# A change to a kernel

A Trainium2 kernel in Tile. Each change is traced through the code before it is run; then its result is given, and at the end why.

## The inputs

From the reference program:

~~~python
D_MODEL = 1024
BATCH = 1
SEQ = 512
DEPTH = 1
DEC_BATCH = 8
DEC_SEQ = 8
PAST_LEN = 4096
PAGE_SIZE = 128
SSM_INNER = D_MODEL
SSM_HEAD_DIM = 64
SSM_HEADS = SSM_INNER // SSM_HEAD_DIM
SSM_GROUPS = 2
SSM_STATE = 128
SSM_CONV = 4
SSM_CHUNK = 64
SSM_CONV_DIM = SSM_INNER + 2 * SSM_GROUPS * SSM_STATE
ML_HEADS = 4
ML_V_DIM = D_MODEL // ML_HEADS
ML_QK_DIM = ML_V_DIM // 2
ML_INNER = ML_HEADS * ML_V_DIM
ML_QK_WIDTH = ML_HEADS * ML_QK_DIM
ML_CHUNK = 64
MIX_WIDTH = SSM_INNER + ML_INNER
IN_WIDTH = SSM_INNER + SSM_CONV_DIM + SSM_HEADS + 2 * ML_QK_WIDTH + ML_INNER + 2 * ML_HEADS + ML_INNER
N_MEM = 256
X_HEADS = 4
X_HEAD_DIM = D_MODEL // X_HEADS
X_WIDTH = X_HEADS * X_HEAD_DIM
FFN_HIDDEN = ((8 * D_MODEL + 3 * 256 - 1) // (3 * 256)) * 256
EPS = 1e-6
kernel_name = 'hymba_ssd_mlstm_memxattn_step'
~~~

The reference program's inputs, by name, type and shape:

~~~text
x_prompt: float32 [1, 512, 1024]
x_sample: float32 [8, 8, 1024]
mem_prompt: float32 [1, 256, 1024]
state_ssm: float32 [1, 8, 16, 64, 128]
state_conv: float32 [1, 8, 3, 1536]
state_mlstm_c: float32 [1, 8, 4, 128, 256]
state_mlstm_n: float32 [1, 8, 4, 128]
state_mlstm_m: float32 [1, 8, 4]
cache_mem_k: float32 [1, 8, 256, 4, 256]
cache_mem_v: float32 [1, 8, 256, 4, 256]
g_pre_mix: float32 [1, 1024]
w_in: float32 [1, 1024, 5656]
conv_w: float32 [1, 4, 1536]
conv_b: float32 [1, 1536]
dt_bias: float32 [1, 16]
a_log: float32 [1, 16]
d_skip: float32 [1, 16]
g_ssm_out: float32 [1, 1024]
b_igate: float32 [1, 4]
b_fgate: float32 [1, 4]
g_mlstm_out: float32 [1, 1024]
w_out: float32 [1, 2048, 1024]
g_post_mix: float32 [1, 1024]
g_mem: float32 [1, 1024]
w_mem_k: float32 [1, 1024, 1024]
w_mem_v: float32 [1, 1024, 1024]
g_pre_x: float32 [1, 1024]
w_xq: float32 [1, 1024, 1024]
w_xo: float32 [1, 1024, 1024]
g_post_x: float32 [1, 1024]
g_pre_ffn: float32 [1, 1024]
w_gate: float32 [1, 1024, 2816]
w_up: float32 [1, 1024, 2816]
w_down: float32 [1, 2816, 1024]
g_post_ffn: float32 [1, 1024]
~~~

## The kernel

This version passes the check below. Parts that the changes do not touch are left out, as marked.

~~~python
from contextlib import ExitStack
import ml_dtypes
import numpy as np
import concourse.bacc as bacc
import concourse.bass as bass
import concourse.tile as tile
from concourse import mybir
from concourse.bass_utils import run_bass_kernel_spmd
F32 = mybir.dt.float32
F32R = mybir.dt.float32r
BF16 = mybir.dt.bfloat16
AF = mybir.ActivationFunctionType
# ... lines 13 to 15 left out
P = 128
# ... lines 17 to 93 left out
def build(nc, tc, ctx, I, O):
    V, A, G, S, TE = nc.vector, nc.scalar, nc.gpsimd, nc.sync, nc.tensor
    mm = TE.matmul
    cp = ctx.enter_context(tc.tile_pool(name="const", bufs=1))
    wp = ctx.enter_context(tc.tile_pool(name="weights", bufs=1))
# ... lines 99 to 102 left out
    spb = ExitStack()
# ... lines 104 to 131 left out
    def hi_lo(pool=None):
        hi = (pool or wp).tile([P, 1024], F32R, name="whi", tag="whi", bufs=NWX if pool else 3)
        if pool:
            pool.tile([P, 32], F32, name="shift", tag="shift")
        return hi, (pool or wp).tile([P, 1024], F32R, name="wlo", tag="wlo", bufs=NWX if pool else 3)
    def split_w(src, n=1024, cut=CUT, acc=False, pool=None, to=None, raw=None, piece=None, behind=None, after=None):
        if raw is None:
            raw = wp.tile([P, 1024], F32, name="raw", tag="raw", bufs=2)
        loads.append(S.dma_start(raw[:, :n], src))
        if to:
            with tc.issue_after(after.ins) if after else ExitStack():
                A.copy(to[0], raw[:, :n])
            with tc.issue_after(behind.ins) if behind else ExitStack():
                for a in range(0, n, piece or n):
                    b = a + (piece or n)
                    wlows.append(V.tensor_tensor(to[1][:, a:b], raw[:, a:b], to[0][:, a:b].bitcast(F32), op=ALU.subtract))
            return to
        hi, lo = hi_lo(pool)
        casts.append(A.copy(hi[:, :n], raw[:, :n]))
        for e, a, b in ((V, 0, cut), (G, cut, n)):
# ... lines 152 to 154 left out
            elif b > a:
                e.tensor_tensor(lo[:, a:b], raw[:, a:b], hi[:, a:b].bitcast(F32), op=ALU.subtract)
        return hi, lo
    def split(hi, lo, src, eng=None, cast=None):
        c = (cast or A.copy)(hi, src)
        (eng or V).tensor_tensor(lo, src, hi.bitcast(F32), op=ALU.subtract)
        return c
    products = []
    def gemm(ps, units, xh, xl, t0, n, k0=0, k1=None, order=None, late=0):
        tiles = [(hi[:, j * P:(j + 1) * P], lo[:, j * P:(j + 1) * P]) for hi, lo, nk in units for j in range(nk)]
        order = order or range(len(tiles))
        for i, k in list(enumerate(order))[k0:k1]:
# ... lines 167 to 182 left out
    def rstd_cols(ssq, chunks, name, d=1024.0, alloc=None):
        nch = len(chunks)
        ps = (alloc or BP)("ps_ss")
        for j in range(nch):
            for i, t_ in enumerate(ssq):
# ... lines 188 to 190 left out
    def turn_sums(ps, c0, ssq, chunks, out):
        for c, (t0, _) in enumerate(chunks):
# ... lines 193 to 214 left out
        V.tensor_tensor(a, y, y, op=ALU.mult)
        V.scalar_tensor_tensor(a, a, -0.5, v, op0=ALU.mult, op1=ALU.mult)
        rops.append(V.scalar_tensor_tensor(r, a, 1.5, y, op0=ALU.add, op1=ALU.mult))
        return r
    def rstd_rows(rc, chunks, out, alloc=None, copy=None):
        for c0 in range(0, len(chunks), 3):
# ... lines 221 to 224 left out
            for j, (t0, n) in enumerate(part):
# ... lines 226 to 232 left out
    def add_sq(pool, ssq, src, j, w=T, eng=None, t0=0, q=None):
# ... lines 234 to 240 left out
    def load_mem(hl, raw):
        for k in range(KT):
            A.activation(hl[:, 0, k, :], raw[:, k, :], AF.Copy, scale=PAR("g_mem", k))
            V.scalar_tensor_tensor(hl[:, 1, k, :], raw[:, k, :], PAR("g_mem", k), hl[:, 0, k, :].bitcast(F32),
                                   op0=ALU.mult, op1=ALU.subtract)
    stv = ExitStack()
# ... lines 247 to 262 left out
    st = ExitStack()
# ... lines 264 to 267 left out
    for _ in range(NWARM):
        mm(psw[:, 0:256], wz[:, 0:128], wz, start=True, stop=True, skip_group_check=True)
    S.dma_start(par, I["par"])
    wl = [wp.tile([P, 1024], F32R, name="wlo", tag="wlo", bufs=3) for _ in range(2)]
    RT = {k: wp.tile([P, 3], F32, name=k + "_r", tag=k + "_r") for k in ("px0", "p30", "px1", "p31")}
    wi = [(wp.tile([P, 1024], F32R, name="whi", tag="whi", bufs=3), lo) for lo in wl]
    raws = [wp.tile([P, 1024], F32, name="raw", tag="raw", bufs=2) for _ in range(2)]
    for k in range(KT):
# ... lines 276 to 287 left out
        for t0, n in ([(0, T)] if k else HALVES):
            ts_ = slice(t0, t0 + n)
            uhk = A.activation(uh[:, k, ts_], xraw[:, k, ts_], AF.Copy, scale=PAR("g_pre", k))
            ulk = V.scalar_tensor_tensor(ul[:, k, ts_], xraw[:, k, ts_], PAR("g_pre", k), uh[:, k, ts_].bitcast(F32),
                                         op0=ALU.mult, op1=ALU.subtract)
        if k % 2 == 0:
            for i in range(2):
                with tc.issue_after(uhk.ins), tc.issue_after(ulk.ins):
                    split(wi[i][0][:, c], wi[i][1][:, c], raws[i][:, c], cast=None if k or i else lambda *_: None)
# ... lines 297 to 299 left out
    ps0 = [[GP("ps_in")[:, :n] for _, n in HALVES], [GP("ps_in")[:, :256], MP("ps_in")[:, :320]]]
# ... lines 301 to 308 left out
    with tc.issue_after(uhk.ins), tc.issue_after(ulk.ins):
        w2 = split_w(I["win"][3], cut=1024, raw=sp.tile([P, 1024], F32, name="raw2"))
# ... lines 311 to 315 left out
    ps0.append([MP("ps_in")[:, :n] for _, n in HALVES])
    gemm(ps0[2][0], [(*w2, KT)], U, UL, 0, 256)
    stop = gemm(ps0[2][1], [(*w2, KT)], U, UL, 256, 320, 0, NSS)
    with tc.issue_after(stop.ins), tc.high_priority(offset=300):
# ... lines 320 to 331 left out
    with tc.issue_after(stop.ins), tc.high_priority(offset=300):
# ... lines 333 to 336 left out
    def fetch(i, cut=CUT):
        with tc.issue_after(pows[0].ins), tc.issue_after(rops[0].ins):
            with ExitStack() as after:
# ... lines 340 to 342 left out
    def in_tile(i, evac, cut=CUT):
# ... lines 344 to 349 left out
        else:
# ... lines 351 to 355 left out
            with tc.issue_after(behind[i].ins) if i in behind else ExitStack():
# ... lines 357 to 359 left out
    V.tensor_scalar(ghalf, ghalf, 0.5, None, op0=ALU.mult)
    stb = ExitStack()
# ... lines 362 to 368 left out
    stgp = ExitStack()
# ... lines 370 to 376 left out
    def gate_tile():
# ... lines 378 to 380 left out
        h3, l3 = [w.rearrange("p (k c) -> p k c", c=P) for w in (hi, lo)]
        V.tensor_copy(h3[:, :, 64:104], l3[:, :, 0:40])
# ... lines 383 to 393 left out
    st = ExitStack()
# ... lines 395 to 399 left out
    def conv_tile(j, dst):
# ... lines 401 to 408 left out
        with ExitStack() as after:
# ... lines 410 to 456 left out
    V.tensor_scalar(pl, e1, L1P[9], None, op0=ALU.mult)
    for k in range(8, -1, -1):
        V.scalar_tensor_tensor(pl, pl, L1P[k], e1, op0=ALU.add, op1=ALU.mult)
    V.scalar_tensor_tensor(pl, x36, 0.0, pl, op0=ALU.max, op1=ALU.add)
# ... lines 461 to 463 left out
    V.tensor_tensor_scan(cum, rmask, la, 0.0, op0=ALU.mult, op1=ALU.add)
    r4 = slice(32, 36)
    r1 = row("r1", 100)
    with tc.issue_after(pows[0].ins):
        G.memset(r1, 0.0)
    A.copy(r1[0:16, :], cum[0:16, :])
    A.copy(r1[32:48, :], pl[0:16, :])
    i2, mrw, mp = row("i2"), row("mrw", tag="xg"), row("mp", tag="pl")
    l2, gpr = row("l2", tag="e1"), row("gpr", tag="rmask")
    G.tensor_copy(l2[r4, :], la[r4, :])
    G.memset(l2[r4, TP:T:8], NEG)
# ... lines 475 to 478 left out
    V.tensor_tensor_scan(mrw[r4, :], l2[r4, :], i2[r4, :], 0.0, op0=ALU.add, op1=ALU.max)
# ... lines 480 to 484 left out
    V.tensor_tensor(sx[r4, :], cum[r4, :], mrw[r4, :], op=ALU.subtract)
    sx_done = V.tensor_tensor(sx[r4, :], sx[r4, :], mp[r4, :], op=ALU.add)
    V.tensor_tensor(gpr[r4, :], ig[r4, :], cum[r4, :], op=ALU.subtract)
    V.tensor_tensor(gpr[r4, :], gpr[r4, :], mp[r4, :], op=ALU.subtract)
    r2 = row("r2", 4, tag="i2")
    A.copy(r1[64:68, :], gpr[r4, :])
    A.copy(r1[96:100, :], sx[r4, :])
    A.copy(r2, mrw[r4, :])
    V.tensor_copy(cdup, cum[0:16, TP:T].unsqueeze(1).to_broadcast([16, 2, TS]))
    A.copy(mrow, r2[:, TP:T])
    btt, d1t = row("btt", 48, BF16, tag="ig"), row("d1t", 48, tag="e1")
    for st_, src, n in ((cumst, cum[0:16, :], 16), (sxst, sx[r4, :], 4)):
# ... lines 497 to 501 left out
        with tc.issue_after(sx_done.ins):
            V.tensor_tensor(d1, src, bt, op=ALU.subtract)
        V.tensor_copy(bt, d1)
        A.copy(st_[32:32 + n, :], bt)
        V.tensor_tensor(d1, d1, bt, op=ALU.subtract)
        A.copy(st_[64:64 + n, :], d1)
    with tc.issue_after(products[140].ins), tc.high_priority(offset=1000):
        psc = MP("ps_ct")
        for c in range(4):
            TE.transpose(psc[:, c * 104:c * 104 + 100], r1[:, c * P:(c + 1) * P], ident[0:100, 0:100])
            TE.transpose(psc[:, c * 104 + 100:c * 104 + 104], r2[:, c * P:(c + 1) * P], ident[0:4, 0:4])
        A.copy(CT[:, 0:4, :], psc[:, 0:416].rearrange("p (c k) -> p c k", c=4))
        psc = MP("ps_ct2")
        TE.transpose(psc[:TS, 0:100], r1[:, TP:T], ident[0:100, 0:100])
        TE.transpose(psc[:TS, 100:104], r2[:, TP:T], ident[0:4, 0:4])
# ... lines 517 to 520 left out
        V.tensor_tensor(wend[:, 0:4, :], en[:, :, 0:16], CT[:, 0:4, 0:16], op=ALU.subtract)
# ... lines 522 to 526 left out
        V.tensor_tensor(wend[:TS, 4, :], pse[:TS, 0:16], CT[:TS, 4, 0:16], op=ALU.subtract)
# ... lines 528 to 535 left out
    S.dma_start(O["mo"][:, 0:1], r2[:, 511:512])
    S.dma_start(O["mo"][:, 1:9], r2[:, 519:576:8])
    stgp.close()
    y = xs
    st = ExitStack()
# ... lines 541 to 617 left out
    def stacks(pool, a, b, hb, nb=1):
# ... lines 619 to 624 left out
        V.tensor_tensor(sa_[l, :], a[r, :], sa_[r, :].bitcast(F32), op=ALU.subtract)
        A.copy(sb_[r, :], b[r, :])
        V.tensor_tensor(sb_[o, :], b[r, :], sb_[r, :].bitcast(F32), op=ALU.subtract)
        A.copy(sb_[l, :], b[r, :])
        return sa_, sb_
    st2 = ExitStack()
# ... lines 631 to 658 left out
    for g in range(2):
# ... lines 660 to 666 left out
        V.tensor_tensor(lm, pb3[:TS], CT[:TS, 4, 8 * g:8 * g + 8].unsqueeze(2).to_broadcast([TS, 8, TS]), op=ALU.subtract)
# ... lines 668 to 687 left out
    for b in range(4):
        hns = [sd.tile([P, 16, 64], F32, name="h0", tag="t4", bufs=4) for _ in range(2)]
# ... lines 690 to 697 left out
        for hb in range(2):
# ... lines 699 to 701 left out
            with tc.issue_after(mults[7].ins) if b == 2 else ExitStack():
# ... lines 703 to 728 left out
    def gemm_tok(src, xh_, xl_, chunks, evac, cut=CUT, units=None):
        units = units or [split_w(src[:, i, :], cut=cut) for i in range(2)]
        ps = GP("ps_v")
        for c, (t0, n) in enumerate(chunks):
# ... lines 733 to 742 left out
    def values(g):
        units, banks = {}, {}
        def unit(u):
            units[u] = split_w(I["wv"][g][:, u, :], cut=1024)
# ... lines 747 to 752 left out
        def products(u, c, first, last):
# ... lines 754 to 770 left out
            if n == TS:
                o = vts[:TS, 2 * g:2 * g + 2, 0:256]
                with tc.issue_after(exps[13].ins) if g else ExitStack():
# ... lines 774 to 778 left out
        for u in range(4):
            with tc.issue_after(added[0].ins) if g == 0 and u < 2 else ExitStack():
# ... lines 781 to 793 left out
    st = ExitStack()
    mp_ = st.enter_context(tc.tile_pool(name="mlp", bufs=1, reuse_waits="tile"))
    def head_norm(num, ex, n4, pool, jk):
        ss = pool.tile([P, n4], F32, name="hn_ss", tag="hn_ss", bufs=2)
        for c in range(n4):
            A.activation(jk, num[:, c, 0:256], AF.Square, accum_out=ss[:, c:c + 1])
        d = pool.tile([P, n4], F32, name="hn_d", tag="hn_d", bufs=2)
        den = num[:, :, 256:257].rearrange("p c o -> p (c o)")
        V.scalar_tensor_tensor(d, den, -1.0, den, op0=ALU.mult, op1=ALU.max)
        V.tensor_tensor(d, d, ex, op=ALU.max)
        V.reciprocal(d, d)
        v = pool.tile([P, n4], F32, name="hn_v", tag="hn_v", bufs=2)
        yy = pool.tile([P, n4], F32, name="hn_y", tag="hn_y", bufs=2)
        a = pool.tile([P, n4], F32, name="hn_a", tag="hn_a", bufs=2)
        V.tensor_tensor(v, d, d, op=ALU.mult)
        V.tensor_tensor(v, v, ss, op=ALU.mult)
        V.tensor_scalar(v, v, 1.0 / 256.0, EPS, op0=ALU.mult, op1=ALU.add)
        G.tensor_tensor(yy, v, C32("nhalf")[:, :n4], op=ALU.pow)
        V.tensor_tensor(a, yy, yy, op=ALU.mult)
        V.scalar_tensor_tensor(a, a, -0.5, v, op0=ALU.mult, op1=ALU.mult)
        V.scalar_tensor_tensor(a, a, 1.5, yy, op0=ALU.add, op1=ALU.mult)
        V.tensor_tensor(a, a, d, op=ALU.mult)
        return a
    for h in range(4):
        q, k = qk[:, h, :], qk[:, 4 + h, :]
        psb = MP("ps_d")
        mm(psb, sel[:68, h:h + 1].to_broadcast([68, P]), sxst[:, 0:TP], start=True, stop=True)
        qs = mp_.tile([P, 384], F32, name="qs", tag="qs", bufs=2)
        A.activation(qs, psb[:, P:TP], AF.Exp)
        G.tensor_tensor(qs, qs, q[:, P:TP], op=ALU.mult)
        dm = mp_.tile([P, 512], F32, name="dm", tag="dm", bufs=2)
        for c in range(4):
            V.scalar_tensor_tensor(dm[:, c * P:(c + 1) * P], psb[:, c * P:(c + 1) * P], CT[:, c, 64 + h:65 + h],
                                   C16("maskp"), op0=ALU.add, op1=ALU.add)
        A.activation(dm, dm, AF.Exp)
        pss = MP("ps_s")
        for c in range(4):
            mm(pss[:, c * P:(c + 1) * P], k[:, c * P:(c + 1) * P], q[:, c * P:(c + 1) * P], start=True, stop=True,
               skip_group_check=True)
        V.tensor_tensor(dm, dm, pss, op=ALU.mult)
        psk = MP("ps_k")
        for c in range(4):
            TE.transpose(psk[:, c * P:(c + 1) * P], k[:, c * P:(c + 1) * P], ident)
        kw = mp_.tile([P, 4, P], F32, name="kw", tag="kw", bufs=2)
        V.tensor_tensor(kw, psk.rearrange("p (c k) -> p c k", c=4), wendm[:, 0:4, h:h + 1].to_broadcast([P, 4, P]),
                        op=ALU.mult)
        num = mp_.tile([P, 4, 257], F32, name="num", tag="num", bufs=2)
        for c in range(4):
            psn = MP("ps_n")
            mm(psn[:, 0:257], dm[:, c * P:(c + 1) * P], vt[c][:, h, 0:257], start=True, stop=c == 0)
            if c:
                mm(psn[:, 0:257], qs[:, (c - 1) * P:c * P], cprev[:, 0:257], start=False, stop=True)
            V.tensor_copy(num[:, c, :], psn[:, 0:257])
            psc = MP("ps_c")
            mm(psc[:, 0:257], kw[:, c, :], vt[c][:, h, 0:257], start=True, stop=True)
            cn = mp_.tile([P, 258], F32, name="cst_", tag="cst_", bufs=4)
            if c == 0:
                A.copy(cn[:, 0:257], psc[:, 0:257])
            else:
                V.scalar_tensor_tensor(cn[:, 0:257], cprev[:, 0:257], scalem[:, c, h:h + 1], psc[:, 0:257],
                                       op0=ALU.mult, op1=ALU.add)
            cprev = cn
        f = head_norm(num, expnm[:, :, h:h + 1].rearrange("p c o -> p (c o)"), 4, mp_,
# ... lines 857 to 863 stand in the diff
                ht = TE.transpose(pst[:, c * P:(c + 1) * P], num[:, c, dv * P:(dv + 1) * P], ident)
            htc = A.copy(qk[:, 4 * dv + h, 0:TP], pst)
    st2 = ExitStack()
    ms = st2.enter_context(tc.tile_pool(name="mls", bufs=1, side="right", reuse_waits="tile"))
    psb = BP("ps_ds")
    pb3 = psb[:, 0:256].rearrange("p (h t) -> p h t", h=4)
    for h in range(4):
        mm(psb[:, h * TS:(h + 1) * TS], sel[:68, h:h + 1].to_broadcast([68, P]), sxst[:, TP:T], start=h == 0, stop=h == 3,
           skip_group_check=True)
    es = vt4_[:, 4128:4384].rearrange("p (h t) -> p h t", h=4)
    A.activation(es, pb3, AF.Exp)
    masks4 = C16("masks")[:TS, :].unsqueeze(1).to_broadcast([TS, 4, TS])
    ds_ = ms.tile([TS, 4, TS], F32, name="ds_")
    V.tensor_tensor(ds_, pb3[:TS], CT[:TS, 4, 64:68].unsqueeze(2).to_broadcast([TS, 4, TS]), op=ALU.add)
    G.tensor_tensor(ds_, ds_, masks4, op=ALU.add)
    A.activation(ds_, ds_, AF.Exp)
    pss = BP("ps_ss")
    for h in range(4):
        mm(pss[:TS, h * TS:(h + 1) * TS], qk[:, 4 + h, TP:T], qk[:, h, TP:T], start=True, stop=True, skip_group_check=True)
    V.tensor_tensor(ds_, ds_, pss[:TS, 0:256].rearrange("p (h t) -> p h t", h=4), op=ALU.mult)
    qpad = ms.tile([P, 4, NB, 32], F32, name="qpad")
    G.memset(qpad, 0.0)
    for b in range(NB):
        G.tensor_tensor(qpad[:, :, b, (b % 4) * 8:(b % 4) * 8 + 8], qk[:, 0:4, TP + 8 * b:TP + 8 * b + 8],
                        es[:, :, 8 * b:8 * b + 8], op=ALU.mult)
    psk = BP("ps_ks")
    for h in range(4):
        TE.transpose(psk[:TS, h * P:(h + 1) * P], qk[:, 4 + h, TP:T], ident)
    kws = ms.tile([TS, 4, P], F32, name="kws")
    V.tensor_tensor(kws, psk[:TS, :].rearrange("p (h k) -> p h k", h=4),
                    wendm[:TS, 4, :].unsqueeze(2).to_broadcast([TS, 4, P]), op=ALU.mult)
    for hb in range(2):
        r = slice(32 * hb, 32 * hb + 32)
        kst, vst = stacks(ms, kws.rearrange("p h k -> p (h k)"), vts.rearrange("p h k -> p (h k)"), hb)
        psn = BP("ps_nh")
        for h in range(4):
            mm(psn[32 * h:32 * h + 32, 0:257], ds_[r, h, r], vt[4][r, h, 0:257], start=True, stop=False,
               tile_position=(32 * hb, 32 * h), skip_group_check=True)
        for b in range(4):
            bb = 4 * hb + b
            c0 = ms.tile([P, 4, 258], F32, name="c0", tag="t4", bufs=4)
            S.dma_start(c0, I["c0"][bb])
            for h in range(4):
                mm(psn[32 * h:32 * h + 32, 0:257], qpad[:, h, bb, :], c0[:, h, 0:257], start=False, stop=b == 3,
                   skip_group_check=True)
            km = ms.tile([96, 512], F32R, name="km", tag="km", bufs=1)
            A.activation(km, kst.bitcast(F32), AF.Copy, scale=C32("bmask")[:96, b:b + 1])
            cn = c0
            for h in range(4):
                ps = BP("ps_cu")
                mm(ps[:, 0:258], km[:, h * P:(h + 1) * P], vst[:, h * 258:(h + 1) * 258], start=True, stop=True)
                V.scalar_tensor_tensor(cn[:, h, :], c0[:, h, :], es[:, h, 8 * bb + 7:8 * bb + 8], ps[:, 0:258],
                                       op0=ALU.mult, op1=ALU.add)
            S.dma_start(O["cs"][bb], cn)
        num = ms.tile([P, 1, 257], F32, name="nums", tag="nums", bufs=1)
        V.tensor_copy(num[:, 0, :], psn[:, 0:257])
        m4 = ms.tile([4, 4, 32], F32, name="m4t", tag="m4t", bufs=1)
        V.tensor_tensor(m4, C32("m4")[:4, :].rearrange("p (h t) -> p h t", h=4),
                        mrow[:, r].unsqueeze(1).to_broadcast([4, 4, 32]), op=ALU.mult)
        psx = BP("ps_mx")
        mm(psx[:, 0:1], m4.rearrange("p h t -> p (h t)"), ones[:4, :], start=True, stop=True)
        ex = ms.tile([P, 1], F32, name="exs", tag="exs", bufs=2)
        A.activation(ex, psx[:, 0:1], AF.Exp, scale=-1.0)
        hn = ms.tile([P, 256], F32, name="hns", tag="hns", bufs=1)
        f = head_norm(num, ex, 1, ms, hn)
        V.tensor_scalar(hn, num[:, 0, 0:256], f, None, op0=ALU.mult)
        pst = BP("ps_hts")
        for dv in range(2):
            TE.transpose(pst[:, dv * P:(dv + 1) * P], hn[:, dv * P:(dv + 1) * P], ident)
        A.copy(qk[:, :, TP + 32 * hb:TP + 32 * hb + 32], pst[:, 0:256].rearrange("p (d t) -> p d t", d=8))
    st2.close()
    st.close()
    def tmp():
        return zp.tile([P, 512], F32, name="tmp", tag="tmp", bufs=2)
    def z_evac(j):
        def ev(t0, n, ps):
            t = tmp()[:, 0:n]
            with tc.issue_after(mults[15].ins) if t0 and j == 0 else ExitStack():
                V.tensor_tensor(ps, ps, rxb[:, t0:t0 + n], op=ALU.mult)
            A.activation(t, ps, AF.Tanh, scale=0.5)
            V.scalar_tensor_tensor(t, t, 1.0, ps, op0=ALU.add, op1=ALU.mult)
            yj = y[:, j, t0:t0 + n]
            V.scalar_tensor_tensor(yj, t, 0.5, yj, op0=ALU.mult, op1=ALU.mult)
            add_sq(None, ssqg[j // 4], yj, j % 4, n, t0=t0, q=t)
        return ev
    behind[21] = inner[6]
    split_behind.update({22: (mults[13],), 23: (exps[13], mults[13]), 24: (exps[15], mults[15])})
    ssqg = [zp.tile([P, 640], F32, name="ssqg%d" % g) for g in range(2)]
    for g in range(2):
        G.memset(ssqg[g][:, T:640], 1.0)
    for j in range(8):
        in_tile(21 + j, z_evac(j), CUT if j else 1024)
    big0 = ctx.enter_context(tc.tile_pool(name="big0", bufs=1, side="right", reuse_waits="tile"))
    def SL0(name, dt=F32R):
        return big0.tile([P, KT, T], dt, name=name, tag="s0", bufs=1)
    mixs_h = SL0("mixs_h")
    big0.tile([P, 16], F32, name="shift", tag="shift")
    mixs_l = SL(2, "mixs_l", F32R)
    sos = ExitStack()
    wo = sos.enter_context(tc.tile_pool(name="mixsums", bufs=1, side="right", reuse_waits="tile"))
    tmh, tml = [[wo.tile([P, 4, 288], F32R, name=k + str(m), tag=k + str(m)) for m in range(4)] for k in ("tmh", "tml")]
    ES = [slice(t0, t0 + n) for t0, n in EHALVES]
    (M11, M12), (M21, M22) = [[y[:, 4 * k:4 * k + 4, c] for c in ES] for k in range(2)]
    gn_rc = {}
    def gn_stats(g):
        gn_rc[g] = ssqg[g], turned_cols(ssqg[g], CHUNKS, "rg%d" % g, 512.0, GP)
    def gn_apply(g):
        rb, rc = gn_rc[g]
        rb = rb[:, 0:T]
        rstd_rows(rc, CHUNKS, rb, GP)
        for j in range(4 * g, 4 * g + 4):
# ... lines 975 to 982 stand in the diff
    ogs = zp.tile([P, KT, TS], F32, name="ogs")
    def og_evac(j):
        def ev(t0, n, ps):
            t = tmp()[:, 0:n]
            V.tensor_tensor(t, ps, rxb[:, t0:t0 + n], op=ALU.mult)
            A.activation(t, t, AF.Tanh, scale=0.5)
            hm = qk[:, 4 * (j % 2) + j // 2, t0:t0 + 256]
            V.scalar_tensor_tensor(hm, t[:, 0:256], 1.0, hm, op0=ALU.add, op1=ALU.mult)
            if t0:
                G.tensor_copy(ogs[:, j, :], t[:, 256:320])
        return ev
    GN = {0: lambda: gn_stats(0), 1: lambda: gn_stats(1), 2: lambda: gn_apply(0), 4: lambda: gn_apply(1)}
    for j in range(8):
        in_tile(29 + j, og_evac(j))
        if j in GN:
            GN[j]()
    mixed_sums((0, M11, M12, M11), (2, M12, M22, M12), (1, M22, M22, M11), (3, M21, M21, M22))
    def mixm_parts(js, p_):
        for j in js:
            hm = qk[:, 4 * (j % 2) + j // 2, 0:TP]
            with tc.issue_after(p_.cast.ins):
                A.activation(mixm_h[:, j, 0:TP], hm, AF.Copy, scale=ghalf[:, j:j + 1])
            with tc.issue_after(p_.low.ins):
                V.scalar_tensor_tensor(mixm_l[:, j, 0:TP], hm, ghalf[:, j:j + 1], mixm_h[:, j, 0:TP].bitcast(F32),
                                       op0=ALU.mult, op1=ALU.subtract)
    def mixm_samples():
        o4 = ogs.rearrange("p (h d) t -> p h d t", d=2)
        for d in range(2):
            V.scalar_tensor_tensor(o4[:, :, d], o4[:, :, d], 1.0, qk[:, 4 * d:4 * d + 4, TP:T], op0=ALU.add, op1=ALU.mult)
        V.tensor_tensor(ogs, ogs, ghalf.unsqueeze(2).to_broadcast([P, KT, TS]), op=ALU.mult)
        split(mixm_h[:, :, TP:T], mixm_l[:, :, TP:T], ogs)
    mixm_samples()
    stv.close()
    svs = ExitStack()
    wv = svs.enter_context(tc.tile_pool(name="mixweights", bufs=1, reuse_waits="tile"))
    f = SL(5, "f_mix")
    evs = []
    def k4(t_):
        return t_.rearrange("p (k c) -> p k c", c=P)
    HA, HB, HALL = slice(0, 512), slice(512, 1024), slice(0, 1024)
    m11, m21, m22 = [[[t_[:, 4 * k + m, c] for m in range(4)] for t_ in (mixs_h, mixs_l)]
                     for k, c in ((0, ES[0]), (1, ES[0]), (1, ES[1]))]
    tm = [[[t_[m][:, k, :] for k in range(4)] for t_ in (tmh, tml)] for m in range(4)]
    class Mixed:
        def __init__(s, j):
            s.j, s.side = j, j // 2 % 2
            src = [I["wout"][j + k, 0] for k in range(2)]
            s.r1 = wp.tile([P, 1024], F32, name="raw", tag="raw", bufs=2)
            s.r2 = wv.tile([P, 1024], F32, name="rawm", tag="rawm", bufs=2)
# ... lines 1032 to 1047 stand in the diff
            V.tensor_tensor(s.r2[:, HA], s.r1[:, HA], s.r2[:, HA], op=ALU.subtract)
            V.tensor_tensor(d4, s.r1[:, HB], sm[:, HA], op=ALU.subtract)
            A.copy(h3, s.r2)
            V.tensor_tensor(ls, k4(s.r2[:, HA]), k4(h3[:, HA]).bitcast(F32), op=ALU.subtract)
            s.cast = A.copy(h4, k4(d4))
            s.low = V.tensor_tensor(k4(l3[:, HB]), k4(d4), h4.bitcast(F32), op=ALU.subtract)
            s.w = [(k4(h1[:, HA]), k4(l1[:, HA])), (k4(h1[:, HB]), k4(l1[:, HB])), (k4(h2[:, HA]), k4(l2[:, HA])),
                   (k4(h2[:, HB]), k4(l2[:, HB])), (k4(h3[:, HA]), ls), (k4(h3[:, HB]), k4(l3[:, HA])), (h4, k4(l3[:, HB]))]
        def bank(s):
            return (MP if s.side else GP)("ps_o")[:, :288]
        def mul(s, ps, w, b, start=True):
            fh, fl = s.w[w]
            for k in range(4):
                mm(ps, fh[:, k, :], b[0][k], start=start and k == 0, stop=False, skip_group_check=True)
                mm(ps, fh[:, k, :], b[1][k], start=False, stop=False, skip_group_check=True)
                m = mm(ps, fl[:, k, :], b[0][k], start=False, stop=k == 3, skip_group_check=True)
            return m
        def put(s, a, i, ps, first):
            o = f[:, s.j + a, ES[i]]
            if first:
                evs.append(A.copy(o, ps))
            else:
                V.tensor_tensor(o, o, ps, op=ALU.add)
        def early(s):
            s.x, y_ = s.bank(), s.bank()
            with tc.issue_after(whole.ins) if s.j == 2 else ExitStack():
                s.mul(s.x, 0, m11)
            s.put(0, 0, s.x, True)
            s.mul(y_, 1, m21)
            s.put(0, 0, y_, False)
        def mid(s):
            s.mul(s.x, 2, tm[1], False)
            s.put(0, 1, s.x, True)
            s.z = s.bank()
            s.mul(s.z, 3, tm[0])
            s.mul(s.x, 4, tm[2], False)
            s.put(1, 1, s.x, True)
            s.put(1, 1, s.z, False)
        def late(s):
            s.mul(s.x, 5, tm[3], False)
            s.put(1, 0, s.x, True)
            s.mul(s.z, 6, m22, False)
            s.put(0, 1, s.z, False)
    PRE = [("xo", 0), ("xo", 1), ("g", 0), ("u", 0), ("g", 1), ("u", 1), ("g", 2), ("u", 2)]
    pre = dr.tile([P, len(PRE), 1024], F32, name="pre")
    ahead, turns = [], list(range(len(PRE)))
    def ahead_src(n):
        k, j = PRE[n]
# ... lines 1096 to 1102 stand in the diff
        with tc.issue_after(p_.cast.ins):
            A.activation(t_, t_.bitcast(F32), AF.Copy, scale=-1.0)
        G.dma_start(t_, ahead_src(n_), accum_op=ALU.add)
    def store_ahead(n_, t_, p_):
        with tc.issue_after(p_.low.ins):
            S.dma_start(pre[:, n_, :], t_.bitcast(F32))
    def presplit(n, left):
        while len(ahead) > left:
            n_, t_ = ahead.pop(0)
            h_ = at.tile([P, 1024], F32R, name="preh", tag="prh", bufs=1)
            with tc.issue_after(evs[-1].ins):
                A.copy(h_, t_)
            V.tensor_tensor(t_, t_, h_.bitcast(F32), op=ALU.subtract)
            G.dma_start(pre[:, n_, :], t_)
        for _ in range(n):
            n_ = turns.pop(0)
            t_ = at.tile([P, 1024], F32, name="prel", tag=("pr", "prl", "mv")[n_ % 3], bufs=1)
            G.dma_start(t_, ahead_src(n_))
            ahead.append((n_, t_))
    def out1(j):
        with tc.issue_after(ht.ins) if j == 0 else ExitStack():
# ... lines 1124 to 1130 stand in the diff
        pair_ = Mixed(j)
        pair_.early()
        if before:
# ... lines 1134 to 1143 stand in the diff
    sos.close()
    phs = ExitStack()
    ph = phs.enter_context(tc.tile_pool(name="rows", bufs=1, side="right", reuse_waits="tile"))
    spb.close()
    pn.append(ctx.enter_context(tc.tile_pool(name="pn", bufs=1, space=PSUM, reuse_waits="tile")))
    def ssq_tile(name):
        ssq = ph.tile([P, 640], F32, name=name, tag="ssq", bufs=2)
        G.memset(ssq[:, T:640], 1.0)
        return ssq
    def post_rstd(i, ssq, rb, name):
        return rstd_rows(turned_cols(ssq, HCHUNKS[i], name, alloc=B0), HCHUNKS[i], rb, B0)
    def post_add(i, f, x, rb, js=range(8), pool=True):
        t0, n = HALVES[i]
        c = slice(t0, t0 + n)
        for j in js:
            e = G if pool and j % 3 == 1 else V
            e.tensor_tensor(f[:, j, c], f[:, j, c], rb[:, c], op=ALU.mult)
            e.tensor_tensor(x[:, j, c], x[:, j, c], f[:, j, c], op=ALU.add)
    def pre_parts(i, x, h_, l_, gain, js=range(8)):
        t0, n = HALVES[i]
        c = slice(t0, t0 + n)
        for j in js:
            A.activation(h_[:, j, c], x[:, j, c], AF.Copy, scale=PAR(gain, j))
            V.scalar_tensor_tensor(l_[:, j, c], x[:, j, c], PAR(gain, j), h_[:, j, c].bitcast(F32),
                                   op0=ALU.mult, op1=ALU.subtract)
    def pre_sums(i, x, ssq, js=range(8)):
        t0, n = HALVES[i]
        for j in js:
            add_sq(ph, ssq, x[:, j, t0:t0 + n], j, n, t0=t0)
    def pre_stats(i, x, ssq, rb, name):
        pre_sums(i, x, ssq)
        rc = turned_cols(ssq, HCHUNKS[i], name, alloc=B1)
        rstd_rows(rc, HCHUNKS[i], rb, B1)
        return rc
    def rb_tile(name):
        return ph.tile([P, T], F32, name=name, tag="rb", bufs=2)
    recent = {}
    def weights(key, src, n=1024, pool=None, cut=CUT, acc=False):
        for kept in recent.values():
            for k, w in kept:
                if k == key:
                    return w
        kept = recent.setdefault(pool, [])
        kept.append((key, split_w(src, n, cut, acc, pool)))
        if len(kept) > (NWX if pool else 3):
            kept.pop(0)
        return kept[-1][1]
    st = ExitStack()
    at = st.enter_context(tc.tile_pool(name="attn", bufs=1, reuse_waits="tile"))
    memh = at.tile([P, 2, KT, 256], F32R, name="memhl")
    mem1 = SL(1, "memraw", F32, (P, 4608))
    memraw = mem1[:, 0:2048].rearrange("p (k t) -> p k t", t=256)
    spare = [mem1[:, a:a + 1024] for a in (2048, 3072)]
    rmem_b = at.tile([P, 256], F32, name="rmem_b")
    ssqm, ssq = ssq_tile("ssqm"), ssq_tile("ssqo")
    presplit(2, 0)
    for j in range(4):
        k2 = slice(2 * j, 2 * j + 2)
        with tc.issue_after(loads[-1].ins):
            S.dma_start(memraw[:, k2, :], I["memT"][:, k2, :])
    def memory(ks):
        for k in ks:
            A.activation(memh[:, 0, k, :], memraw[:, k, :], AF.Copy, scale=PAR("g_mem", k))
            V.scalar_tensor_tensor(memh[:, 1, k, :], memraw[:, k, :], PAR("g_mem", k), memh[:, 0, k, :].bitcast(F32),
                                   op0=ALU.mult, op1=ALU.subtract)
            add_sq(ph, ssqm, memraw[:, k, :], k, 256)
    rmem = {}
    def memory_norm():
        rmem[0] = turned_cols(ssqm, CHUNKS[:2], "rmem", alloc=B1)
        rstd_rows(rmem[0], CHUNKS[:2], rmem_b, B1)
    def o2_evac(j):
        def ev(t0, n, ps):
            fj = f[:, j, t0:t0 + n]
            V.tensor_tensor(fj, fj, ps, op=ALU.add)
            add_sq(ph, ssq, fj, j, n, t0=t0)
            evs.append(A.activation(fj, fj, AF.Copy, scale=PAR("g_pmix", j)))
        return ev
    def out2(j, i):
        return gemm2([(*weights(("o", j), I["wout"][j, 1], cut=1024), KT)], act(mixm_h), act(mixm_l), o2_evac(j), "ps_o2", [i])
    x = SL(1, "x1")
    S.dma_start(x[:, 0:4, :], I["xT"][:, 0:4, :])
    S.dma_start(x[:, 4:8, :], I["xT"][:, 4:8, :])
    u2h = SL(3, "u2h", F32R)
    u2l = SL(4, "u2l", F32R)
    rb, rb2 = rb_tile("po_rb"), rb_tile("p2_rb")
    ssq2 = ssq_tile("ssq2")
    wmh, wml = SL0("wmh").rearrange("p k t -> p (k t)"), SL(2, "wml", F32R).rearrange("p k t -> p (k t)")
    wm = [(wmh[:, 16 + 1024 * i:1040 + 1024 * i], wml[:, 48 + 1024 * i:1072 + 1024 * i]) for i in range(4)]
    def wm_split(i):
        with tc.issue_after(loads[-1].ins):
            loads.append(S.dma_start(spare[i % 2], I["wmk"][6 + i] if i < 2 else I["wmv"][3][:, i - 2, :]))
        split(*wm[i], spare[i % 2])
    def chain2(i, js):
        for j in js:
            post_add(i, f, x, rb, [j], False)
            pre_parts(i, x, u2h, u2l, "g_prex", [j])
# ... lines 1240 to 1246 stand in the diff
    for j in range(4, 8):
        out2(j, 1)
    m = out2(7, 0)
    with tc.issue_after(m.ins):
        rc = turned_cols(ssq, HCHUNKS[1], "po1", alloc=B0)
    m = out2(6, 0)
    with tc.issue_after(m.ins):
        rstd_rows(rc, HCHUNKS[1], rb, B0)
    chain2(1, range(0, 4))
    out2(5, 0)
    chain2(1, range(4, 8))
    out2(4, 0)
    rc2 = {}
    s5 = SL(5, "kva", F32, (P, 4608))
    steps = iter(())
    def sample_step(m):
        with tc.issue_after(m.ins):
            next(steps, None)
    def mem_act(i):
        return lambda k, t0, n: memh[:, i, k, t0:t0 + n]
    def mem_key(h, ws=None):
        mk = at.tile([P, 2, 2, 256], F32R, name="mk", tag="mk", bufs=1)
        mo = at.tile([P, 2, 256], F32, name="mko", tag="mo", bufs=2)
        for kk in range(2):
            ps = GP("ps_mk")[:, 0:256]
            m = gemm(ps, [(*(ws[kk] if ws else split_w(I["wmk"][2 * h + kk])), KT)], mem_act(0), mem_act(1), 0, 256)
            if kk == 0:
                sample_step(m)
            V.tensor_tensor(mo[:, kk, :], ps, rmem_b, op=ALU.mult)
            split(mk[:, 0, kk, :], mk[:, 1, kk, :], mo[:, kk, :], None if ws else G)
        S.dma_start(O["mk"][:, 2 * h:2 * h + 2, :], mo)
        return (mk, m) if ws else mk
    def mem_value(h, ws=None):
        mv = at.tile([P, 2, 2, 256], F32R, name="mv", tag="mv", bufs=1)
        mo = at.tile([P, 2, 256], F32, name="mvo", tag="mo", bufs=2)
        def ev(_, ps):
            for c in range(2):
                A.activation(mo[:, c, :], ps[:, c * 256:(c + 1) * 256], AF.Copy, scale=rmem[0][:, c:c + 1])
            split(mv[:, 0], mv[:, 1], mo)
            S.dma_start(O["mv"][:, :, h * 256:(h + 1) * 256], mo)
        if not ws:
            with tc.issue_after(turned[-1].ins) if len(turned) > 1 else ExitStack():
                ws = [split_w(I["wmv"][h][:, i, :]) for i in range(2)]
        m = gemm_tok(I["wmv"][h], mem_act(0), mem_act(1), CHUNKS[:2], ev, units=ws)
        return mv, m
    qh = SL0("qh")
    ql = SL(2, "ql", F32R)
    qsm = at.tile([P, 8, TS], F32, name="qsm")
    def xq(j, i):
        return gemm2([(*weights(("xq", j), I["wxq"][j], cut=1024 if i else CUT), KT)], act(u2h), act(u2l), q_evac(j), "ps_xq", [i])
    def q_evac(j):
        def ev(t0, n, ps):
            c = slice(t0, t0 + 256)
            A.copy(qh[:, j, c], ps[:, 0:256])
            V.tensor_tensor(ql[:, j, c], ps[:, 0:256], qh[:, j, c].bitcast(F32), op=ALU.subtract)
# ... lines 1302 to 1354 left out
    kxs = ExitStack()
# ... lines 1356 to 1359 left out
        t_ = kv[turn[0] % len(kv)].rearrange("p (h m) -> p h m", h=4)
# ... lines 1361 to 1388 left out
        V.reduce_max(mx, pr, axis=AX.X)
# ... lines 1390 to 1392 left out
        V.tensor_scalar(pr, pr, sm, None, op0=ALU.mult)
# ... lines 1394 to 1397 left out
    def attn_samples_v(hb):
# ... lines 1399 to 1408 left out
        V.tensor_tensor(ol4, p4, oh4.bitcast(F32), op=ALU.subtract)
# ... lines 1410 to 1453 left out
    wxs = ExitStack()
# ... lines 1455 to 1494 left out
    for j in range(8):
        step = xo(j, 0, wx if 3 < j < 7 else None)
        if j < 3:
            step(0, KT - 2)
            with tc.issue_after(ends[-1].ins) if j else ExitStack():
# ... lines 1500 to 1504 left out
        elif j == 4:
# ... lines 1506 to 1512 left out
    def load(key, src):
        W[key] = wp.tile([P, 1024], F32, name="raw", tag="raw", bufs=2)
        S.dma_start(W[key], src)
    def cast(key, src, low, pool=None):
# ... lines 1517 to 1527 left out
    def low3(u):
        hi, lo = w3[:, 2 * u, :], w3[:, 2 * u + 1, :]
        V.tensor_tensor(lo, W["gu"[u], 3], hi.bitcast(F32), op=ALU.subtract)
# ... lines 1531 to 1547 left out
        V.tensor_tensor(a, y, y, op=ALU.mult)
        V.scalar_tensor_tensor(a, a, -0.5, v, op0=ALU.mult, op1=ALU.mult)
        V.scalar_tensor_tensor(r, a, 1.5, y, op0=ALU.add, op1=ALU.mult)
        R[name] = r
    def root_rows(name, i, alloc):
        ps = alloc("ps_rb")
        for c, (t0, n) in enumerate(ECHUNKS[i]):
# ... lines 1555 to 1567 left out
        V.tensor_tensor(c, c, o, op=ALU.add)
# ... lines 1569 to 1578 left out
    def low(i, j):
        V.tensor_tensor(u3l[:, j, E[i]], f[:, j, E[i]], u3h[:, j, E[i]].bitcast(F32), op=ALU.subtract)
    def input_norms(i, b):
        for q, p in enumerate((0, 0.45, 0.9, 1.58)):
# ... lines 1583 to 1600 left out
    for n_, j in enumerate(XO1):
# ... lines 1602 to 1626 left out
    def half_tile(*ms):
        p, n = ms[0][0], len(ms)
        for k in range(KT):
            for m, (_, u, j, i) in enumerate(ms):
# ... lines 1631 to 1645 left out
    for n_, (key, p) in enumerate(order):
        src = I[{"xo": "wxo", "g": "wgate", "u": "wup"}[key[0]]][key[1]]
# ... lines 1648 to 1654 left out
    def minus(out, a, b):
        V.tensor_tensor(out, a, b, op=ALU.subtract)
# ... lines 1657 to 1664 left out
    def lows(n_, src):
        hi, lo = parts(n_)
        tsum[n_] = [[t_[:, m, :] for m in range(4)] for t_ in (hi, lo)]
        V.tensor_tensor(lo, src, hi.bitcast(F32), op=ALU.subtract)
# ... lines 1669 to 1673 left out
    for n_, p, q, src in ((3, 17.95, 18.8, B12), (4, 18.85, 19.25, B21), (1, 21.05, 21.45, B11), (2, 21.5, 22.3, B22)):
# ... lines 1675 to 1681 left out
    class Seven:
        behind = ()
        def weights_of(s, src1, src2, side, low=(None, None)):
            s.n, s.side, s.src1, s.src2, s.made = src1.shape[-1] // 2, side, src1, src2, low
            s.LA, s.LB, s.all = slice(0, s.n), slice(s.n, 2 * s.n), slice(0, 2 * s.n)
            s.r1 = wp.tile([P, 1024], F32, name="raw", tag="raw", bufs=2)
            S.dma_start(s.r1[:, s.all], src1)
        def load(s):
            s.h4, s.ls = [t_[:, 0:s.n // P, 288 + P * s.side:416 + P * s.side] for t_ in (u3h, u3l)]
            s.r2 = fp.tile([P, 1024], F32, name="rawx", tag="rawx", bufs=2)
            S.dma_start(s.r2[:, s.all], s.src2)
            if not few:
                few.extend(fp.tile([P, 3], F32, name="pf1" + k) for k in "_v _y _a _r".split())
            s.l1 = fp.tile([P, 1024], F32R, name="wacc", tag="wacc", bufs=2)
            with ExitStack() as after:
                for t_ in s.behind:
                    after.enter_context(tc.issue_after(t_.ins))
                s.low(s.l1[:, s.all], s.r1[:, s.all], s.src1, s.made[0])
        def low(s, out, raw, src, made):
            if made is not None:
                G.dma_start(out, made)
            else:
                A.activation(out, raw, AF.Copy, scale=-1.0)
                G.dma_start(out, src, accum_op=ALU.add)
        def high1(s):
            s.h1 = wp.tile([P, 1024], F32R, name="whi", tag="whi", bufs=3)
            s.c1 = A.copy(s.h1[:, s.all], s.r1[:, s.all])
        def sums(s):
            V.tensor_tensor(sw[:, s.LB], s.r2[:, s.LA], s.r2[:, s.LB], op=ALU.add)
            V.tensor_tensor(sw[:, s.LA], sw[:, s.LB], s.r1[:, s.LA], op=ALU.subtract)
        def parts2(s):
            s.h2, s.l2 = [wp.tile([P, 1024], F32R, name=k, tag=k, bufs=3) for k in ("whi", "wlo")]
            for c in (s.LB, s.LA) if isinstance(s, Down) else [s.all]:
                A.copy(s.h2[:, c], sw[:, c])
            V.tensor_tensor(s.l2[:, s.all], sw[:, s.all], s.h2[:, s.all].bitcast(F32), op=ALU.subtract)
        def diffs(s):
            V.tensor_tensor(s.r2[:, s.LA], s.r1[:, s.LA], s.r2[:, s.LA], op=ALU.subtract)
            s.d4 = fp.tile([P, 512], F32, name="d4", tag="d4")
            V.tensor_tensor(s.d4[:, 0:s.n], s.r1[:, s.LB], sw[:, s.LA], op=ALU.subtract)
        def place3(s):
            s.h3, s.l3 = [wp.tile([P, 1024], F32R, name=k, tag=k, bufs=3) for k in ("whi", "wlo")]
            s.low(s.l3[:, s.LA], s.r2[:, s.LB], s.src2[:, s.LB], s.made[1])
        def parts3(s):
            A.copy(s.h3[:, s.all], s.r2[:, s.all])
            V.tensor_tensor(s.ls, K3(s.r2[:, s.LA]), K3(s.h3[:, s.LA]).bitcast(F32), op=ALU.subtract)
        def parts4(s):
            split(s.h4, K3(s.l3[:, s.LB]), K3(s.d4[:, 0:s.n]))
        def factor(s, w):
            if w == 6:
                return s.h4, K3(s.l3[:, s.LB])
# ... lines 1732 to 1791 left out
    class Hidden:
# ... lines 1793 to 1810 left out
        def sums(s, j):
            q, g = (j - 4) // 2 % 3, gates(j)
            for out, p, m in ((g[0][0], g[0][1], g[0][0]), (g[0][1], g[1][1], g[0][1]), (g[1][1], g[1][1], g[0][0]),
                              (g[1][0], g[1][0], g[1][1])):
                V.tensor_tensor(out, p, m, op=ALU.subtract)
# ... lines 1816 to 1859 left out
    def pair(j, up, store):
        def make():
            with tc.issue_after(pp[1].ev2.ins) if j == 6 and not up else ExitStack():
# ... lines 1863 to 1867 left out
    def down_chunk(nk, order, last, w_of, evac, n1):
# ... lines 1869 to 1873 left out
        for n_, (j, i) in enumerate(order[:3]):
# ... lines 1875 to 1877 left out
        for n_, (j, i) in enumerate(order):
# ... lines 1879 to 1898 left out
    with tc.manual_schedule(engines={TE.engine, A.engine, V.engine, G.engine, S.engine}):
        for p, _, fn in plan:
# ... lines 1901 to 1903 left out
        fp = ctx.enter_context(tc.tile_pool(name="ffn", bufs=1, reuse_waits="tile"))
# ... lines 1905 to 1907 left out
        tps = ExitStack()
        tp = tps.enter_context(tc.tile_pool(name="sums", bufs=1, side="right", reuse_waits="tile"))
        cc = tp.tile([P, 576], F32, name="cc", tag="cc")
        for p, _, fn in plan:
# ... lines 1912 to 1916 left out
    def w_first(j):
        if j not in firsts:
            with tc.issue_after(pp[0].ev3.ins) if j < 2 else ExitStack():
                raw = wp.tile([P, 1024], F32, name="raw", tag="raw", bufs=2)
                for k in (j, j + 1):
                    firsts[k] = split_w(I["wdown"][k, :, 0:512], 512, 512, raw=raw[:, 512 * (k - j):512 * (k - j) + 512])
# ... lines 1923 to 1933 left out
    for n_, j0 in enumerate((10, 16)):
# ... lines 1935 to 1947 left out
    def w_of(j):
        if j not in kept:
# ... lines 1950 to 1956 left out
            raw = fp.tile([P, 1024], F32, name="rawx", tag="rawx", bufs=2) if j % 2 else sw if j == 4 else None
            kept[j] = split_w(src, 768, 768, raw=raw, to=None if j > 4 else (wdh[:, j, :], wdl[:, j, :]),
# ... lines 1959 to 1963 left out
        V.tensor_tensor(fj, fj, ps, op=ALU.add)
# ... lines 1965 to 1972 left out
    def sums(name, terms, chunks, first, last):
        if first:
            tail["ss", name] = B0("ps_ss")
        for m, (t_, b) in enumerate(terms):
            for c, (t0, _) in enumerate(chunks):
# ... lines 1978 to 1995 left out
        V.tensor_tensor(a, y, v, op=ALU.mult)
        V.scalar_tensor_tensor(r, a, -0.5, y, op0=ALU.mult, op1=ALU.mult)
        V.scalar_tensor_tensor(r, r, 1.5, a, op0=ALU.add, op1=ALU.mult)
        tail[name] = r
    def root_rows1():
        tail["ps"] = ps = B0("ps_rb")
        for c, (t0, n) in enumerate(HCHUNKS[1]):
# ... lines 2003 to 2024 left out
        V.tensor_tensor(c, c, o, op=ALU.add)
# ... lines 2026 to 2036 left out
    for q, p in enumerate((2.95, 4.1, 5.1, 6.1)):
# ... lines 2038 to 2040 left out
    def token_rows(src, i, ps, js=range(4)):
# ... lines 2042 to 2046 left out
    def x_rows(i):
        if i % 2 == 0:
            xr.append(wp.tile([P, 2, 4, P], F32, name="raw", tag="raw", bufs=2))
# ... lines 2050 to 2058 left out
        V.scalar_tensor_tensor(o, ft[i], rc, o, op0=ALU.mult, op1=ALU.add)
# ... lines 2060 to 2063 left out
    def scaled():
# ... lines 2065 to 2080 left out
    at_(9.0, scaled)
# ... lines 2082 to 2085 left out
    with tc.manual_schedule(engines={TE.engine, A.engine, V.engine, G.engine, S.engine}):
        for _, _, fn in plan:
# ... lines 2088 to 2098 left out
def pack(inp):
# ... lines 2100 to 2130 left out
    out["wv"] = _halves(v)
# ... lines 2132 to 2171 left out
def kernel(**inputs):
# ... lines 2173 to 2176 left out
    with tile.TileContext(nc, **TCOPT) as tc:
        with ExitStack() as ctx:
# ... lines 2179 to 2181 left out
~~~

## The check

Each version is built for the chip and then run in the instruction-level simulator with its race detector on. The run must end, and the outputs must be finite and agree with the reference within bounds. A version can fail by a data race, a semaphore race, a deadlock, NaN or inf, wrong values, a read of memory that it has not written, or a refusal by the build. The simulator fills memory that was never written with NaN and refuses most reads of bytes that still belong to an earlier tile. Tile gives a tile its slot at its first write; tiles of one tag take their slots in the order in which the code first writes them, while other ready work may be reordered; a deadlock over slots is found when the kernel is built.

## Change 1, to the kernel above

~~~diff
--- before.py
+++ after.py
@@ -857,7 +857,7 @@
                       mp_.tile([P, 256], F32, name="hn_jk", tag="hn_jk", bufs=1))
         S.dma_start(O["cp"][:, h, :], cprev[:, 0:257])
         for c in range(4):
-            V.tensor_scalar(num[:, c, 0:256], num[:, c, 0:256], f[:, c:c + 1], None, op0=ALU.mult)
+            scaled = V.tensor_scalar(num[:, c, 0:256], num[:, c, 0:256], f[:, c:c + 1], None, op0=ALU.mult)
         for dv in range(2):
             pst = MP("ps_ht")
             for c in range(4):
@@ -975,8 +975,9 @@
             V.scalar_tensor_tensor(y[:, j, :], y[:, j, :], PAR("g_ssm", j), rb, op0=ALU.mult, op1=ALU.mult)
             split(mixs_h[:, j, :], mixs_l[:, j, :], y[:, j, :])
     def mixed_sums(*ops):
-        for m, o, p, q in ops:
-            V.tensor_tensor(o, p, q, op=ALU.subtract)
+        for n, (m, o, p, q) in enumerate(ops):
+            with tc.issue_after(scaled.ins) if n else ExitStack():
+                V.tensor_tensor(o, p, q, op=ALU.subtract)
             split(tmh[m], tml[m], o)
     mixm_h = SL(3, "mixm_h", F32R)
     mixm_l = SL(4, "mixm_l", F32R)
@@ -1032,16 +1033,17 @@
             for r, w in zip((s.r1, s.r2), src):
                 loads.append(S.dma_start(r, w))
             h1, h2, h3 = [wp.tile([P, 1024], F32R, name="whi", tag="whi", bufs=3) for _ in range(3)]
-            l2, l3 = [wp.tile([P, 1024], F32R, name="wlo", tag="wlo", bufs=3) for _ in range(2)]
-            l1 = wv.tile([P, 1024], F32R, name="waccm", tag="waccm", bufs=2)
+            l1, l2, l3 = [wp.tile([P, 1024], F32R, name="wlo", tag="wlo", bufs=3) for _ in range(3)]
             h4, ls = [t_[:, 0:4, 288 + P * s.side:416 + P * s.side] for t_ in (mixs_h, mixs_l)]
             sm = wv.tile([P, 1024], F32, name="swm", tag="swm")
             d4 = wv.tile([P, 512], F32, name="d4m", tag="d4m")
-            for out, raw, w in ((l1, s.r1, src[0]), (l3[:, HA], s.r2[:, HB], src[1][:, HB])):
+            def low_by_transfer(out, raw, w):
                 A.activation(out, raw, AF.Copy, scale=-1.0)
                 G.dma_start(out, w, accum_op=ALU.add)
             with tc.issue_after(evs[1].ins) if j == 2 else ExitStack():
                 A.copy(h1, s.r1)
+            V.tensor_tensor(l1, s.r1, h1.bitcast(F32), op=ALU.subtract)
+            low_by_transfer(l3[:, HA], s.r2[:, HB], src[1][:, HB])
             V.tensor_tensor(sm[:, HB], s.r2[:, HA], s.r2[:, HB], op=ALU.add)
             V.tensor_tensor(sm[:, HA], sm[:, HB], s.r1[:, HA], op=ALU.subtract)
             split(h2, l2, sm)
@@ -1096,7 +1098,7 @@
         return I[{"xo": "wxo", "g": "wgate", "u": "wup"}[k]][j]
     def raw_ahead():
         n_ = turns.pop(0)
-        t_ = wv.tile([P, 1024], F32R, name="prem", tag="prem")
+        t_ = wv.tile([P, 1024], F32R, name="prem", tag="prem", bufs=3)
         G.dma_start(t_, ahead_src(n_))
         return n_, t_
     def low_ahead(n_, t_, p_):
@@ -1124,7 +1126,7 @@
             return gemm2([(*split_w(I["wout"][j, 0], cut=1024), KT)], act(mixs_h), act(mixs_l),
                          lambda t0, n, ps: evs.append(A.copy(f[:, j, t0:t0 + n], ps)), "ps_o1")
     out1(0)
-    early_low = raw_ahead()
+    early_lows = [raw_ahead() for _ in range(3)]
     whole = out1(1)
     before = None
     for j in (2, 4, 6):
@@ -1134,10 +1136,9 @@
             before.late()
         pair_.mid()
         before = pair_
-        if j == 4:
-            low_ahead(*early_low, pair_)
-        elif j == 6:
-            store_ahead(*early_low, pair_)
+        low_ahead(*early_lows[j // 2 - 1], pair_)
+        if j > 2:
+            store_ahead(*early_lows[j // 2 - 2], pair_)
         mixm_parts(range(*{2: (0, 3), 4: (3, 6), 6: (6, 8)}[j]), pair_)
     before.late()
     svs.close()
@@ -1240,7 +1241,9 @@
     for j in range(4):
         out2(j, 1)
         out2(j, 0)
-        presplit(min(len(turns), 2 if j else 1), 1 if j < 3 else 0)
+        presplit(min(len(turns), 1), 1 if j < 3 else 0)
+        if not j:
+            store_ahead(*early_lows[2], pair_)
         memory(range(2 * j, 2 * j + 2))
         wm_split(j)
     memory_norm()
~~~

### Trace

1. The hunks in order:
 - Heads: the last `V.tensor_scalar` on `num` gets the name `scaled`; no memory changes.
 - `mixed_sums`: ops 1 to 3 are queued behind `scaled`; tiles `y`, `tmh`, `tml`.
 - `Mixed.__init__`: `l1` moves from `waccm` (pool `wv`, bufs=2) to `wlo` (pool `wp`, bufs=3) and is made by a VectorE subtract. The transfer for `l3[:, HA]` moves after the `h1` copy.
 - `raw_ahead`: tag `prem` gets bufs=3.
 - Three `raw_ahead()` calls before `out1(1)` fill `early_lows`.
 - Loop over j = 2, 4, 6: `low_ahead` on every trip, `store_ahead` at 4 and 6.
 - `out2` loop: at most one presplit load per trip, and `store_ahead(*early_lows[2], pair_)` when j is 0.

2. Is `scaled` bound correctly? `mixed_sums` is called right after the `og_evac` loop. The heads loop has run by then, and `def scaled()` near line 2060 is executed only later, so `.ins` belongs to the h=3, c=3 VectorE instruction. The guarded `V.tensor_tensor` is later in code and on the same engine. The heads' chain does not depend on `tmh` or `tml`. No backward edge arises.

3. Do the four ops keep their values? They are M11=M12-M11, M12=M22-M12, M22=M22-M11, M21=M21-M22. Operands and order are unchanged, and Tile keeps the data dependencies between them. This closes.

4. Space in `wv`. Before: rawm 8192 + waccm 8192 + swm 4096 + d4m 2048 + prem 4096 = 26624 bytes per partition. After: 8192 + 4096 + 2048 + 3*4096 = 26624. `wp` keeps its three `wlo` slots. The total is equal.

5. Can `l1` be made as written? `V.tensor_tensor(l1, s.r1, h1.bitcast(F32), op=ALU.subtract)` has two SBUF inputs starting at partition 0 and an F32R output, the form `split` already uses. `h1` is written by the `A.copy` just before, and `s.r1` by its load. The value w - hi equals the accumulate result of the old form: activation with scale -1.0, then add of w. Legal, and same value.

6. Does `wlo` jam? First writes now come in the order l1, l3, l2 per pair. For j=2, three slots must come from the split_w tiles of the last `in_tile` and of `out1`, whose matmuls need nothing from `Mixed`. For j=4, l1 needs one slot, freed by l1 of pair 2 after its `early`. l3 needs the next, freed by l2 of pair 2 after its `mid`. l2 needs the last, held by l3 of pair 2 until `before.late()`.
 In code, `pair_.early()` stands before `before.late()` and needs only h1 and l1 of pair 4. `late` of pair 2 needs its own h3, l3, h4. `mid` of pair 4 comes after that late. There is no cycle, and j=6 repeats it.

7. Could the ScalarE queue close a cycle? The l3 activation stands before `A.copy(h2)` and `A.copy(h3)`. It may need the release of l2 from pair 2, after that pair's `mid`, which was traced on the previous trip. Its slot needs nothing from the new pair. `h3` already waited for the old `late` in the same way. This closes.

8. The prefetch loads. `turns` starts at 0..7. Three calls pop 0, 1, 2 into three `prem` slots, so no load waits for a store. After `Mixed(2)`, `low_ahead(early_lows[0])` negates and rounds in place and accumulates the source. At j=4 the low of 1 is made and 0 is stored; at j=6 the low of 2 is made and 1 is stored. Index j // 2 - 1 gives 0, 1, 2; j // 2 - 2 gives 0, 1.

9. Do the other entries of `pre` still get written? `presplit(2, 0)` loads 3 and 4. In the `out2` loop j=0 finishes 3 and loads 5; j=1 finishes 4 and loads 6; j=2 finishes 5 and loads 7; j=3 finishes 6 and 7. Tags by n_ % 3: 3 pr, 4 prl, 5 mv, 6 pr, 7 prl. Tile 6 reuses pr after 3 is finished, and 7 reuses prl after 4. All eight entries are covered if the store of 2 is good.

10. The store of entry 2. The tile is `t_ = wv.tile([P, 1024], F32R, name="prem", tag="prem", bufs=3)`, and `wv` is entered in `svs`. The order in code is: trip j=6 with `low_ahead(*early_lows[2], pair_)`, `before.late()`, `svs.close()`, `sos.close()`, then `at = st.enter_context(tc.tile_pool(name="attn", ...))`, `presplit(2, 0)`, and only in the `out2` loop `S.dma_start(pre[:, n_, :], t_.bitcast(F32))`.
 So the tile is read after its pool is closed. The old code issued its only store at j == 6, before the close.

11. Are those bytes handed on? Both `mixweights` and `attn` are default-side pools, and `attn` opens after `svs` closes, so it may take the same range. It holds `memh` (16384 bytes), `rmem_b`, the `prel` tiles and `preh`. `presplit(2, 0)` and the trip-0 presplit write `attn` tiles before the store in code, and `memory(range(0, 2))` writes `memh` just after it. Exact addresses cannot be formed from the printed lines.

12. Does anything hold the slot until that store? `reuse_waits="tile"` makes new tiles wait for releases of old ones. A release gathered when the pool closes knows only the load, the activation and the accumulate. The wrapper `tc.issue_after(p_.low.ins)` names a VectorE instruction, while the store is on the sync queue, so it adds no hold. If releases were instead gathered over the whole trace, the store would be counted and the reuse would wait for it without a cycle, since the store depends only on its own transfer. The printed lines do not settle which, but a tile's life ordinarily ends with its pool.

13. Weighing. Slots, space, values, and the counts of `turns` close. The one fault is the access to `early_lows[2]` after `svs.close()`: its memory has been given up and can belong to an `attn` tile. The forecast is a refused access to a released tile. A pass remains possible if the release waits for late accessors.

Verdict before the run: it reads memory that it has not written, or goes out of bounds (chance of passing: 36 in 100).

### Result

The version passed the check.

## Why change 1 passed

A near version produced NaN or inf:

~~~text
NonfiniteError: pre_4677 has 131072 nan elements, 100%
~~~

From that version to this one:

~~~diff
--- before.py
+++ after.py
@@ -1198,5 +1198,5 @@
     rmem_b = at.tile([P, 256], F32, name="rmem_b")
     ssqm, ssq = ssq_tile("ssqm"), ssq_tile("ssqo")
-    presplit(1, 0)
+    presplit(2, 0)
     for j in range(4):
         k2 = slice(2 * j, 2 * j + 2)
~~~

The easiest place to break is the hand-count of the eight entries of `pre`. Three `raw_ahead()` calls pop 0, 1 and 2, leaving 3 to 7. `presplit(2, 0)` loads 3 and 4. Trips j=0 to 2 of the `out2` loop each finish one entry (3, 4, 5) and load one (5, 6, 7). Trip 3, with left 0, finishes 6 and 7. Entries 0 and 1 are stored in the pair loop, entry 2 by `store_ahead(*early_lows[2], pair_)`.

With `presplit(1, 0)` only 3 is loaded first. Trip 0 finishes nothing, because `while len(ahead) > left` sees one entry, and loads 4. Trips 1 and 2 finish 3 and 4 and load 5 and 6. Trip 3 finishes 5 and 6, then loads 7, which no printed later call finishes. Entry 7 of `pre` stays unwritten. The message gives 131072 NaN elements, 100%, which is 128 x 1024, one whole entry. That it is entry 7 is likely; the message names no index.

The rule comes from the code and the check's statement that unwritten memory is NaN. The late store of entry 2 did not fail in the simulator; that run settles nothing about a chip.

The trace in hindsight. Step 12 went wrong: "A release gathered when the pool closes knows only the load, the activation and the accumulate." That was assumed and then preferred over the alternative in the same step. The Tile notes say the release of a tile "depends on all accessors", and that scheduling is done while exiting the TileContext. So the sync-queue read in `S.dma_start(pre[:, n_, :], t_.bitcast(F32))`, traced after `svs.close()`, can still count as an accessor. A new tile over those bytes would then wait, as `reuse_waits="tile"` suggests. The pass agrees with this but does not show whether the bytes were reused at all.

Step 13 calls that access "The one fault"; the pass contradicts it. Step 9's count is correct on recount, but it did not test how thin the margin is: one load fewer in `presplit(2, 0)` leaves an entry unfinished. The totals in step 4 and the slot order in step 6 hold.

To carry over. When a prefetch queue's loads are redistributed, count every entry through load, finish and store to the last trip. For a tile used after its pool closes, take the release as depending on all traced accessors, as the Tile notes say, before calling it a fault.
